# A change to a kernel

A Trainium2 kernel in Tile for eight cores. Each change is traced through the code before it is run; then its result is given, and at the end why.

## The inputs

From the reference program:

~~~python
D_MODEL = 1024
BATCH = 1
SEQ = 512
DEPTH = 1
N_HEADS = 8
HEAD_DIM = 64
ATTN_WIDTH = N_HEADS * HEAD_DIM
MOBA_BLOCK = 256
MOBA_TOPK = 3
Q_CHUNK = 128
POOL_WINDOWS = (2, 4, 8, 16)
N_POOL_GROUPS = len(POOL_WINDOWS)
POOL_WIDTH = D_MODEL // 2
POOL_GROUP_IN = POOL_WIDTH // N_POOL_GROUPS
POOL_GROUP_OUT = D_MODEL // N_POOL_GROUPS
N_BRANCHES = 2
IN_PROJ_WIDTH = 3 * ATTN_WIDTH + POOL_WIDTH + N_BRANCHES * D_MODEL
N_EXPERT_GROUPS = 4
EXPERTS_PER_GROUP = 8
N_EXPERTS = N_EXPERT_GROUPS * EXPERTS_PER_GROUP
TOP_K_INNER = 2
EXPERT_HIDDEN = 256
N_ADA = 6
EPS = 1e-6
kernel_name = "hybrid_moba_pool_hiermoe_adaln"
_drawn_inputs = setup_float32
def setup_float32(seed: int = 0) -> dict:
    key = jax.random.key(0)
    ks = jax.random.split(key, 24)
    f32 = jnp.float32
    L, D = DEPTH, D_MODEL
    def nrm(k, shape, s):
        return jax.random.normal(k, shape, f32) * s
    return {
        "x": nrm(ks[0], (BATCH, SEQ, D), 1.0),
        "c": nrm(ks[1], (BATCH, D), 1.0),
        "w_ada": nrm(ks[2], (L, D, N_ADA * D), 0.5 * D ** -0.5),
        "b_ada": nrm(ks[3], (L, N_ADA * D), 0.01),
        "norm1": 1.0 + nrm(ks[4], (L, D), 0.05),
        "w_in": nrm(ks[5], (L, D, IN_PROJ_WIDTH), D ** -0.5),
        "q_norm": 1.0 + nrm(ks[6], (L, HEAD_DIM), 0.05),
        "k_norm": 1.0 + nrm(ks[7], (L, HEAD_DIM), 0.05),
        "w_attn_up": nrm(ks[8], (L, ATTN_WIDTH, D), ATTN_WIDTH ** -0.5),
        "w_pool": nrm(ks[9], (L, N_POOL_GROUPS, POOL_GROUP_IN, POOL_GROUP_OUT), POOL_GROUP_IN ** -0.5),
        "pool_scale": 1.0 + nrm(ks[10], (L, D), 0.1),
        "w_out": nrm(ks[11], (L, D, D), D ** -0.5),
        "norm2": 1.0 + nrm(ks[12], (L, D), 0.05),
        "w_router_g": nrm(ks[13], (L, D, N_EXPERT_GROUPS), D ** -0.5),
        "b_router_g": nrm(ks[14], (L, N_EXPERT_GROUPS), 0.01),
        "w_router_e": nrm(ks[15], (L, D, N_EXPERTS), D ** -0.5),
        "b_router_e": nrm(ks[16], (L, N_EXPERTS), 0.01),
        "w1": nrm(ks[17], (L, N_EXPERT_GROUPS, EXPERTS_PER_GROUP, D, EXPERT_HIDDEN), D ** -0.5),
        "w3": nrm(ks[18], (L, N_EXPERT_GROUPS, EXPERTS_PER_GROUP, D, EXPERT_HIDDEN), D ** -0.5),
        "w2": nrm(ks[19], (L, N_EXPERT_GROUPS, EXPERTS_PER_GROUP, EXPERT_HIDDEN, D), EXPERT_HIDDEN ** -0.5),
    }
def setup_float32(seed=0):
    import zlib
    import numpy as np
    out = dict(_drawn_inputs(seed))
    spreads = {}
    factors = {'b_ada': 4.5,
     'norm1': 5.324,
     'q_norm': 8.0,
     'k_norm': 8.0,
     'pool_scale': 3.319,
     'norm2': 3.939,
     'b_router_g': 8.0,
     'b_router_e': 8.0}
    for name, (base, spread) in spreads.items():
        noise = np.random.default_rng([zlib.crc32(name.encode()), seed]).standard_normal(out[name].shape)
        drawn = base * np.exp(spread * noise) if base else spread * noise
        out[name] = __import__('jax').numpy.asarray(drawn.astype(out[name].dtype))
    for name, factor in factors.items():
        out[name] = (out[name] * factor).astype(out[name].dtype)
    return out
def setup_inputs():
    return {k: jnp.asarray(v).astype(jnp.bfloat16) for k, v in setup_float32(0).items()}
~~~

## The kernel

This version passes the check below.

~~~python
import numpy as np
import ml_dtypes
from concourse import mybir
import concourse.bass as bass
F = mybir.dt.float32
BF = mybir.dt.bfloat16
FR = mybir.dt.float32r
H = mybir.dt.float16
ET = mybir.EngineType
U32 = mybir.dt.uint32
ALU = mybir.AluOpType
ACT = mybir.ActivationFunctionType
AX = mybir.AxisListType
ALL = [list(range(8))]
EIGHT = ("core_a", "core_b", "hbm")
EPS = 1e-6
NEG = -1e30
def input_shard_spec():
    grp = ("core_a", "core_b")
    return {
        "w_ada": (None, EIGHT, None),
        "c": (None, EIGHT),
        "w_pool": (None, grp, None, "hbm"),
        "w1": (None, grp, "hbm", None, None),
        "w3": (None, grp, "hbm", None, None),
        "w2": (None, grp, "hbm", None, None),
    }
def _consts():
    p = np.arange(128)
    cb = np.zeros((128, 768), np.float32)
    cb[:, 0:128] = np.eye(128)
    cb[:, 128:256] = np.where(p[None, :] > p[:, None], NEG, 0.0)
    for r in range(12):
        cb[r, 256 + r] = cb[12 + r, 256 + r] = 1.0
    for r in range(16):
        cb[r, 288 + r] = cb[16 + r, 288 + r] = 1.0
    cb[:, 384:512] = (p[:, None] % 64) < (p[None, :] % 64)
    cb[:, 512:576] = np.arange(64)[None, :] + 1
    cb[:, 640:768] = 1.0
    cf = np.zeros((128, 512 + 32 + 8), np.float32)
    cf[:, 0:512] = np.arange(512)[None, :]
    cf[:, 512:544] = np.arange(32)[None, :]
    cf[:, 544:552] = 64 * np.arange(8)[None, :] + (p[:, None] % 64)
    tab = np.zeros((8, 24), np.float32)
    for i in range(8):
        g = i // 2
        w = 2 ** (g + 1)
        tab[i, 0:4] = [1.0 if j <= g else 0.0 for j in range(4)]
        tab[i, 4] = 1.0 / w
        tab[i, 8:24] = 1.0 / np.minimum(np.arange(16) + 1, w)
    return cb.astype(ml_dtypes.bfloat16), cf, tab
def kernel(tc, ins, outs):
    nc = tc.nc
    cbn, cfn, tabn = _consts()
    cb_d = nc.inline_tensor(cbn, name="kc_cb")
    cf_d = nc.inline_tensor(cfn, name="kc_cf")
    tab_d = nc.inline_tensor(tabn, name="kc_tab")
    with tc.sbuf_pool(name="sb", bufs=1) as sb, tc.psum_pool(name="ps", bufs=8) as pp, \
            tc.sbuf_pool(name="mx", bufs=1) as mxp:
        _body(tc, ins, outs, sb, pp, mxp, cb_d, cf_d, tab_d)
def _body(tc, ins, outs, sb, pp, mxp, cb_d, cf_d, tab_d):
    nc = tc.nc
    V, S, G, T, SY = nc.vector, nc.scalar, nc.gpsimd, nc.tensor, nc.sync
    out = outs[0]
    HAND = {ET.PE, ET.Activation, ET.DVE, ET.SP}
    def st(shape, dt, name, **kw):
        return sb.tile(shape, dt, name=name, **kw)
    def after(a, b):
        tc.add_manual_dep(a.ins, b.ins.name,
                          mybir.DependencyInfo(mybir.DependencyClass.Sync, mybir.DependencyReason.DATA), reason="pace")
    def bank(shape=(128, 512), dt=F, name="bank"):
        return pp.tile(list(shape), dt, name=name, tag="b")
    def bcast(dst, src, pattern, n=None):
        kw = {"repeat": pattern} if " S p" not in pattern.split("->")[0] and "S" not in pattern.split("->")[0] else {"rearrange": pattern}
        with tc.collective(replica_groups=ALL, shared_outs=[dst], sems=1) as cc:
            (recv,) = cc.sems
            inc = cc.remote_dma_broadcast_einops(dst, src, remote_sem=recv, **kw)
            cc.wait_inc(recv, inc, acquire=[dst])
    def warm(n, src, first=None):
        d = bank(name="warm")
        for i in range(n):
            m = T.matmul(d[:], src[:, 0:128], src[:, 0:512], start=True, stop=True)
            if first is not None and i == 0:
                after(m, first)
    ROW = [128, 8, 64]
    with tc.manual_schedule(engines=HAND):
        _early(**locals())
def _early(tc, ins, outs, sb, pp, mxp, cb_d, cf_d, tab_d, nc, V, S, G, T, SY, out, HAND, st, after, bank, bcast, ROW, warm):
    ea = tc.sbuf_pool(name="ea", bufs=1)
    eap = ea.__enter__()
    e1 = tc.sbuf_pool(name="e1", bufs=1)
    e1p = e1.__enter__()
    def et(shape, dt, name, **kw):
        return eap.tile(shape, dt, name=name, **kw)
    S.preload_act_table_set("natural_log_exp_and_others")
    vecs = et([128, 128], BF, "vecs")
    V.memset(vecs[:], 0.0)
    ccol = st([128, 1], BF, "ccol")
    SY.dma_start(out=ccol[:], in_=ins["c"][0, :].rearrange("(p o) -> p o", o=1))
    wada = e1p.tile([128, 6144], BF, name="wada")
    SY.dma_start(out=wada[:, 0:1024], in_=ins["w_ada"][0, :, 0:1024])
    SY.dma_start(out=wada[:, 1024:2048], in_=ins["w_ada"][0, :, 1024:2048])
    cb = st([128, 768], BF, "cb")
    SY.dma_start(out=cb[:, 0:128], in_=cb_d[:, 0:128])
    xt = e1p.tile([128, 4, 1024], BF, name="xt")
    for i in range(4):
        SY.dma_start(out=xt[:, i, :], in_=ins["x"][0, i * 128:(i + 1) * 128, :])
    G.dma_start(out=vecs[0:48, :], in_=ins["b_ada"][0, :].rearrange("(a b) -> a b", b=128))
    G.dma_start(out=vecs[48:56, :], in_=ins["norm1"][0, :].rearrange("(a b) -> a b", b=128))
    G.dma_start(out=vecs[56:64, :], in_=ins["norm2"][0, :].rearrange("(a b) -> a b", b=128))
    G.dma_start(out=vecs[64:65, 0:64], in_=ins["q_norm"][:, :])
    G.dma_start(out=vecs[64:65, 64:128], in_=ins["k_norm"][:, :])
    G.dma_start(out=cb[:, 128:768], in_=cb_d[:, 128:768])
    ident = cb[:, 0:128]
    maskS = cb[:, 128:256]
    sel24 = cb[0:24, 256:268]
    sel32 = cb[0:32, 288:304]
    onesb = cb[:, 640:768]
    pid = SY.partition_id()
    p2 = pid >> 1
    epsc = st([128, 1], F, "epsc")
    V.memset(epsc[:], EPS)
    onesf = et([128, 128], F, "onesf")
    V.memset(onesf[:], 1.0)
    hb = et([128, 128], F, "hb")
    V.memset(hb[:], 0.0)
    V.memset(hb[0:64, 0:64], 1.0 / 64)
    V.memset(hb[64:128, 64:128], 1.0 / 64)
    onesH = et([128, 128], FR, "onesH")
    ones1 = st([128, 2], FR, "ones1")
    V.tensor_copy(onesH[:], hb[:])
    V.tensor_copy(ones1[:], onesf[:, 0:2])
    p32 = et([128, 528], F, "p32")
    sa = et([128, 528], F, "sa")
    sbt = et([128, 528], F, "sbt")
    for z0 in (p32, sa, sbt):
        V.memset(z0[:, 0:16], 0.0)
    th = st([128, 1], F, "th")
    S.activation(th[:], ccol[:], ACT.Exp, scale=-1.0)
    V.tensor_scalar(th[:], th[:], 1.0, None, op0=ALU.add)
    V.reciprocal(th[:], th[:])
    ca = st([128, 1], F, "ca")
    V.tensor_tensor(ca[:], th[:], ccol[:], op=ALU.mult)
    chl = st([128, 2], BF, "chl")
    V.tensor_copy(chl[:, 0:1], ca[:])
    V.tensor_tensor(chl[:, 1:2], ca[:], chl[:, 0:1], op=ALU.subtract)
    mod = st([128, 48], F, "mod")
    def ada_mm(c0, c1, nm):
        n = c1 - c0
        ps = bank((128, n, 2), F, "adaps")
        for j in range(n):
            T.matmul(ps[:, j, :], wada[:, (c0 + j) * 128:(c0 + j + 1) * 128], chl[:], start=True, stop=True)
        return st([128, 8, n], F, "evm" + nm), ps
    def ada_send(every, ps, nm):
        n = every.shape[2]
        part = st([128, n], F, "part" + nm)
        red = V.tensor_reduce(part[:], ps[:], axis=AX.X, op=ALU.add)
        bcast(every[:], part[:], "R p f -> S p R f")
        return red
    def ada_recv(every, c0, c1):
        V.tensor_reduce(mod[:, c0:c1], every[:].rearrange("p r f -> p f r"), axis=AX.X, op=ALU.add)
        V.tensor_tensor(mod[:, c0:c1], mod[:, c0:c1], badaT[:, c0:c1], op=ALU.add)
    eva, adaa = ada_mm(0, 16, "a")
    reda = ada_send(eva, adaa, "a")
    win = et([128, 8, 576], BF, "win")
    wi = ins["w_in"]
    def load_win(off, idx, n, o):
        return SY.dma_start(out=win[:, :, o:o + n], in_=wi[0, :, bass.ds(idx * n + off, n)].rearrange("(k p) n -> p k n", p=128))
    after(load_win(0, pid, 64, 0), reda)
    load_win(512, pid, 64, 64)
    load_win(1024, pid, 64, 128)
    load_win(1536, p2, 128, 192)
    tab = st([128, 24], F, "tab")
    SY.dma_start(out=tab[:], in_=tab_d[bass.ds(pid, 1), :].broadcast_to([128, 24]))
    wpl = st([128, 128], BF, "wpl")
    SY.dma_start(out=wpl[:], in_=ins["w_pool"][0, 0, :, :])
    psb = st([128, 1], BF, "psb")
    SY.dma_start(out=psb[:], in_=ins["pool_scale"][0, bass.ds(pid * 128, 128)].rearrange("(p o) -> p o", o=1))
    xo = e1p.tile([64, 1024], BF, name="xo")
    SY.dma_start(out=xo[:], in_=ins["x"][0, bass.ds(pid * 64, 64), :])
    for i in range(4):
        SY.dma_start(out=wada[:, 2048 + i * 1024:3072 + i * 1024], in_=ins["w_ada"][0, :, 2048 + i * 1024:3072 + i * 1024])
    load_win(2048, pid, 128, 320)
    load_win(3072, pid, 128, 448)
    wup = mxp.tile([128, 8, 1024], BF, name="wup", offset=0)
    upv = ins["w_attn_up"][0, :, :].rearrange("(h d) n -> d h n", d=64)
    for i in range(8):
        SY.dma_start(out=wup[0:64, i, :], in_=upv[:, i, :])
    wr = st([128, 8, 40], BF, "wr")
    br = st([1, 40], BF, "br")
    V.memset(wr[:], 0.0)
    V.memset(br[:], -3e38)
    SY.dma_start(out=wr[:, :, 0:4], in_=ins["w_router_g"][0, :, :].rearrange("(k p) n -> p k n", p=128))
    SY.dma_start(out=wr[:, :, 8:40], in_=ins["w_router_e"][0, :, :].rearrange("(k p) n -> p k n", p=128))
    SY.dma_start(out=br[:, 0:4], in_=ins["b_router_g"][:, :])
    SY.dma_start(out=br[:, 8:40], in_=ins["b_router_e"][:, :])
    wout = mxp.tile([128, 8, 1024], BF, name="wout", offset=16384)
    wov = ins["w_out"][0, :, :].rearrange("(k p) n -> p k n", p=128)
    for i in range(8):
        for h in range(2):
            SY.dma_start(out=wout[:, i, 512 * h:512 * h + 512], in_=wov[:, i, 512 * h:512 * h + 512])
    cf = st([128, 552], F, "cf")
    SY.dma_start(out=cf[:], in_=cf_d[:, :])
    xps = [bank((128, 2, 512), BF, "xp") for _ in range(4)]
    warm(2, wada)
    for i in range(4):
        for k in range(8):
            T.transpose(xps[k // 2][:, k % 2, i * 128:(i + 1) * 128], xt[:, i, k * 128:(k + 1) * 128], ident)
        if i == 2:
            vps = bank((128, 128), BF, "vps")
            T.transpose(vps[:], vecs[:], ident)
    warm(4, xt[:, 0, :])
    ssq = st([128, 4], F, "ssq")
    junk = e1p.tile([128, 1024], BF, name="junk")
    junk2 = e1p.tile([128, 1024], BF, name="junk2")
    S.activation(junk[:], xt[:, 0, :], ACT.Square, accum_out=ssq[:, 0:1])
    S.activation(junk[:], xt[:, 1, :], ACT.Square, accum_out=ssq[:, 1:2])
    V.scalar_tensor_tensor(junk2[:], xt[:, 2, :], 1.0, xt[:, 2, :], op0=ALU.mult, op1=ALU.mult, accum_out=ssq[:, 2:3])
    S.activation(junk[:], xt[:, 3, :], ACT.Square, accum_out=ssq[:, 3:4])
    vt = st([128, 96], F, "vt")
    V.tensor_copy(vt[:], vps[:, 0:96])
    badaT, n1T, n2T = vt[:, 0:48], vt[:, 48:56], vt[:, 56:64]
    gain = st([128, 1], F, "gain")
    V.tensor_scalar(gain[0:64, :], vt[0:64, 64:65], 0.125, None, op0=ALU.mult)
    V.tensor_copy(gain[64:128, :], vt[64:128, 64:65])
    ada_recv(eva, 0, 16)
    A1 = st([128, 8], F, "A1")
    V.scalar_tensor_tensor(A1[:], mod[:, 8:16], 1.0, n1T, op0=ALU.add, op1=ALU.mult)
    hh = et([128, 8, 512], BF, "hh")
    hl = et([128, 8, 512], BF, "hl")
    B1 = st([128, 8, 2], BF, "B1")
    rc = st([128, 12], F, "rc")
    rc2 = st([128, 2, 12], BF, "rc2")
    lnr = st([128, 4], F, "lnr")
    qk = bank(name="qk")
    pz = bank(name="pz")
    zbp = None
    rcT = et([24, 128], BF, "rcT")
    rsb = et([128, 512], F, "rsb")
    rib = et([128, 512], F, "rib")
    zb = st([128, 4], F, "zb")
    def zcol(ps, o, k, parts):
        for h in parts:
            T.matmul(ps[:], win[:, k, o:o + 128], h[:, k, :], start=(k == 0 and h is hh), stop=(k == 7 and h is hl),
                     skip_group_check=True)
    def zshift(g, o, n):
        for k in range(8):
            T.matmul(zbp[0:n, g, :], win[:, k, o:o + n], B1[:, k, :], start=(k == 0), stop=(k == 7))
        V.tensor_reduce(zb[0:n, g:g + 1], zbp[0:n, g, :], axis=AX.X, op=ALU.add)
    def rows(dst, r0):
        for i in range(4):
            T.matmul(dst[:, i * 128:(i + 1) * 128], sel24[:, r0 + i:r0 + i + 1].to_broadcast([24, 128]), rcT[:], start=True, stop=True)
    vz = bank((128, 4, 64), F, "vz")
    ORD = (0, 2, 4, 6, 1, 3, 5, 7)
    def vcol(k):
        for h in (hh, hl):
            for i in range(4):
                T.matmul(vz[:, i, :], h[:, k, i * 128:(i + 1) * 128], win[:, k, 128:192], start=(k == 0 and i == 0 and h is hh),
                         stop=(k == 7 and h is hl), skip_group_check=True)
    def hi(ps, o, k):
        T.matmul(ps[:], win[:, k, o:o + 128], hh[:, k, :], start=(k == 0), stop=False, skip_group_check=True)
    def lo(ps, o, k):
        T.matmul(ps[:], win[:, k, o:o + 128], hl[:, k, :], start=False, stop=(k == 7), skip_group_check=True)
    for ki, k in enumerate(ORD):
        xk = xps[k // 2][:, k % 2, :]
        S.activation(hh[:, k, :], xk, ACT.Copy, scale=A1[:, k:k + 1])
        if ki in (2, 5):
            xf = et([128, 512], F, "xf%d" % ki)
            S.activation(xf[:], xk, ACT.Copy, scale=A1[:, k:k + 1])
            G.tensor_tensor(hl[:, k, :], xf[:], hh[:, k, :], op=ALU.subtract)
        else:
            V.scalar_tensor_tensor(hl[:, k, :], xk, A1[:, k:k + 1], hh[:, k, :], op0=ALU.mult, op1=ALU.subtract)
        hi(qk, 0, k)
        if ki > 0:
            lo(qk, 0, ORD[ki - 1])
        if 2 < ki < 7:
            vcol(ORD[ki - 3])
        if 4 < ki < 7:
            hi(pz, 192, ORD[ki - 5])
        if ki == 6:
            S.copy(rcT[:], rps[:])
        if ki == 3:
            S.activation(lnr[:], ssq[:], ACT.Ln, scale=1.0 / 1024, bias=epsc[:, 0:1])
            S.activation(rc[:, 0:4], lnr[:], ACT.Exp, scale=-0.5)
            S.activation(rc[:, 4:8], lnr[:], ACT.Exp, scale=0.5)
            V.tensor_copy(B1[:, :, 0:1], mod[:, 0:8].unsqueeze(2))
            V.tensor_tensor(B1[:, :, 1:2], mod[:, 0:8].unsqueeze(2), B1[:, :, 0:1], op=ALU.subtract)
            V.tensor_scalar(rc[:, 8:12], ssq[:], EPS / 1024, EPS * EPS, op0=ALU.mult, op1=ALU.add)
            V.tensor_copy(rc2[:, 0, :], rc[:])
            V.tensor_tensor(rc2[:, 1, :], rc[:], rc2[:, 0, :], op=ALU.subtract)
        if ki == 5:
            rps = bank((24, 128), BF, "rps")
            T.transpose(rps[:], rc2[:].rearrange("p a b -> p (a b)"), ident)
    zbp = bank((128, 4, 2), F, "zbp")
    for k in range(8):
        T.matmul(zbp[:, 0, :], win[:, k, 0:128], B1[:, k, :], start=(k == 0), stop=(k == 7))
    V.tensor_reduce(zb[:, 0:1], zbp[:, 0, :], axis=AX.X, op=ALU.add)
    rbp = bank(name="rbp")
    rows(rbp, 4)
    S.copy(rib[:], rbp[:])
    vcol(ORD[4])
    vcol(ORD[5])
    lo(qk, 0, 7)
    qf = et([128, 512], F, "qf")
    qsq = et([128, 512], FR, "qsq")
    rq = et([128, 512], F, "rq")
    qkn = et([128, 512], F, "qkn")
    Lq = et([128, 512], BF, "Lq")
    K1 = et([128, 512], BF, "K1")
    K2 = et([128, 512], BF, "K2")
    vx = et([128, 4, 64], FR, "vx")
    C = [slice(0, 256), slice(256, 512)]
    msq = [bank((128, 256), F, "msq") for _ in range(2)]
    for a in range(2):
        V.scalar_tensor_tensor(qf[:, C[a]], rib[:, C[a]], zb[:, 0:1], qk[:, C[a]], op0=ALU.mult, op1=ALU.add)
        S.activation(qsq[:, C[a]], qf[:, C[a]], ACT.Square)
    def msqmm(a):
        for i in range(2):
            T.matmul(msq[a][:, i * 128:(i + 1) * 128], sel24[:, 8 + 2 * a + i:9 + 2 * a + i].to_broadcast([24, 128]), rcT[:],
                     start=(i == 0), stop=False, skip_group_check=True)
        T.matmul(msq[a][:], onesH[:], qsq[:, C[a]], start=False, stop=True, skip_group_check=True)
    def qnorm(a):
        c = C[a]
        S.activation(rq[:, c], msq[a][:], ACT.Ln)
        S.activation(rq[:, c], rq[:, c], ACT.Exp, scale=-0.5)
        V.scalar_tensor_tensor(qkn[:, c], qf[:, c], gain[:, 0:1], rq[:, c], op0=ALU.mult, op1=ALU.mult)
    def qhi(a):
        c = C[a]
        S.copy(K1[64:128, c], qkn[64:128, c])
        S.copy(Lq[0:64, c], qkn[0:64, c])
        return G.tensor_copy(K1[0:64, c], qkn[64:128, c])
    def qlo(a):
        c = C[a]
        V.tensor_tensor(K2[64:128, c], qkn[64:128, c], K1[64:128, c], op=ALU.subtract)
        V.tensor_tensor(Lq[64:128, c], qkn[0:64, c], Lq[0:64, c], op=ALU.subtract)
        V.tensor_copy(K2[0:64, c], K2[64:128, c])
    rbp2 = bank(name="rbp2")
    vcol(ORD[6])
    vcol(ORD[7])
    rows(rbp2, 0)
    S.copy(rsb[:], rbp2[:])
    evb, adab = ada_mm(16, 48, "b")
    msqmm(0)
    msqmm(1)
    for k in ORD[2:]:
        hi(pz, 192, k)
    for k in range(8):
        lo(pz, 192, k)
    ada_send(evb, adab, "b")
    qnorm(0)
    qnorm(1)
    qhi(0)
    qlo(0)
    kc = qhi(1)
    for i in range(4):
        S.activation(vx[:, i, :], vz[:, i, :], ACT.Copy, scale=rc[:, i:i + 1])
    for i in range(8):
        after(G.tensor_copy(wup[64:128, i, :], wup[0:64, i, :]), kc)
    qlo(1)
    V.tensor_tensor(p32[:, 16:528], pz[:], rsb[:], op=ALU.mult)
    mneg = st([128, 4], F, "mneg")
    den = st([128, 4], F, "den")
    rden = st([128, 4], F, "rden")
    diag = et([128, 4, 128], F, "diag")
    P = et([128, 1280], F, "P")
    POFF = [0, 128, 384, 768]
    pT = [et([128, 384], FR, "pT0"), et([128, 512], FR, "pT1"), et([128, 384], FR, "pT2")]
    PT = {(0, 0): (0, 0), (0, 1): (0, 128), (1, 1): (0, 256), (0, 2): (1, 0), (0, 3): (1, 128), (1, 2): (1, 256), (1, 3): (1, 384),
          (2, 2): (2, 0), (2, 3): (2, 128), (3, 3): (2, 256)}
    at = et([128, 512], BF, "at")
    sps = {}
    def score(i):
        n = 128 * (i + 1)
        ps = sps[i] = bank((128, n), F, "sp")
        T.matmul(ps[:], Lq[:, i * 128:n], K1[:, 0:n], start=True, stop=False)
        T.matmul(ps[:], Lq[:, i * 128:n], K2[:, 0:n], start=False, stop=False)
        T.matmul(ps[:, i * 128:n], ident, maskS, start=False, stop=True)
    def softmax(i):
        n = 128 * (i + 1)
        V.reduce_max(mneg[:, i:i + 1], sps[i][:], axis=AX.X, negate=True)
        S.activation(P[:, POFF[i]:POFF[i] + n], sps[i][:], ACT.Exp, bias=mneg[:, i:i + 1], accum_out=den[:, i:i + 1])
    def recip(i):
        V.reciprocal(rden[:, i:i + 1], den[:, i:i + 1])
        V.tensor_scalar(diag[:, i, :], ident, rden[:, i:i + 1], None, op0=ALU.mult)
    tps = {}
    def turn(i):
        for j in range(i + 1):
            g, c0 = PT[(j, i)]
            if g not in tps:
                tps[g] = bank((128, (384, 512, 384)[g]), F, "tp")
            T.matmul(tps[g][:, c0:c0 + 128], P[:, POFF[i] + 128 * j:POFF[i] + 128 * j + 128], diag[:, i, :], start=True, stop=True)
    avs = {}
    def weigh(a):
        av = avs[a] = bank((64, 256), F, "av")
        n = 2 * a + 2
        for j in range(n):
            lo = max(128 * j, 256 * a)
            g, c0 = PT[(j, lo // 128)]
            w = 256 * a + 256 - lo
            T.matmul(av[:, 256 - w:256], vx[:, j, :], pT[g][:, c0:c0 + w], start=(j == 0), stop=(j == n - 1))
    def attend(a):
        S.activation(at[0:64, C[a]], avs[a][:], ACT.Identity, bias=zb[0:64, 1:2])
        return V.scalar_tensor_tensor(at[64:128, C[a]], avs[a][:], zb[0:64, 1:2], at[0:64, C[a]], op0=ALU.add, op1=ALU.subtract)
    pool_bufs = [p32, sa, sbt, sa, sbt]
    def pool_step(j):
        sh = 1 << j
        V.scalar_tensor_tensor(pool_bufs[j + 1][:, 16:528], pool_bufs[j][:, 16 - sh:528 - sh], tab[:, j:j + 1], pool_bufs[j][:, 16:528],
                               op0=ALU.mult, op1=ALU.add)
    pl = et([128, 512], F, "pl")
    plh = et([128, 512], BF, "plh")
    pll = et([128, 512], BF, "pll")
    def pool_end():
        V.scalar_tensor_tensor(pl[:, 16:512], sbt[:, 32:528], tab[:, 4:5], p32[:, 32:528], op0=ALU.mult, op1=ALU.subtract)
        V.tensor_tensor(pl[:, 0:16], sbt[:, 16:32], tab[:, 8:24], op=ALU.mult)
        V.tensor_tensor(pl[:, 0:16], pl[:, 0:16], p32[:, 16:32], op=ALU.subtract)
    gpre = et([128, 2, 512], F, "gpre")
    gsend = st([128, 2, 512], F, "gsend")
    gpz = bank(name="gpz")
    def gate_lin(q, ps, bias):
        V.tensor_tensor(gpre[:, q, :], ps[:], rsb[:], op=ALU.mult)
        V.tensor_scalar(gpre[:, q, :], gpre[:, q, :], bias, -80.0, op0=ALU.add, op1=ALU.max)
    def gate_exp(q, dst):
        S.activation(gpre[:, q, :], gpre[:, q, :], ACT.Exp, scale=-1.0)
        S.activation(gpre[:, q, :], gpre[:, q, :], ACT.Ln, bias=1.0)
        S.activation(dst, gpre[:, q, :], ACT.Exp, scale=-1.0)
    score(0)
    score(1)
    softmax(0)
    softmax(1)
    ada_recv(evb, 16, 48)
    g1 = mod[:, 16:24]
    A2 = st([128, 8], F, "A2")
    V.scalar_tensor_tensor(A2[:], mod[:, 32:40], 1.0, n2T, op0=ALU.add, op1=ALU.mult)
    B2s = st([128, 8, 2], BF, "B2s")
    V.tensor_copy(B2s[:, :, 0:1], mod[:, 24:32].unsqueeze(2))
    V.tensor_tensor(B2s[:, :, 1:2], mod[:, 24:32].unsqueeze(2), B2s[:, :, 0:1], op=ALU.subtract)
    m2 = st([128, 2, 2, 8], BF, "m2")
    V.tensor_copy(m2[:, :, 0, :], B2s[:].rearrange("p k q -> p q k"))
    V.tensor_copy(m2[:, 0, 1, :], mod[:, 40:48])
    V.tensor_tensor(m2[:, 1, 1, :], mod[:, 40:48], m2[:, 0, 1, :], op=ALU.subtract)
    gaz = bank(name="gaz")
    for k in range(2):
        zcol(gaz, 320, k, (hh, hl))
    score(2)
    score(3)
    softmax(2)
    softmax(3)
    recip(0)
    recip(1)
    for k in range(2, 8):
        zcol(gaz, 320, k, (hh, hl))
    for g, o, n in ((1, 128, 64), (2, 320, 128), (3, 448, 128)):
        for k in range(8):
            T.matmul(zbp[0:n, g, :], win[:, k, o:o + n], B1[:, k, :], start=(k == 0), stop=(k == 7))
    pool_step(0)
    for g, n in ((1, 64), (2, 128), (3, 128)):
        V.tensor_reduce(zb[0:n, g:g + 1], zbp[0:n, g, :], axis=AX.X, op=ALU.add)
    gate_lin(0, gaz, zb[:, 2:3])
    for k in range(4):
        zcol(gpz, 448, k, (hh, hl))
    turn(0)
    turn(1)
    S.copy(pT[0][:], tps[0][:])
    gate_exp(0, gsend[:, 0, :])
    recip(2)
    recip(3)
    pool_step(1)
    pool_step(2)
    pool_step(3)
    pool_end()
    S.copy(plh[:], pl[:])
    V.tensor_tensor(pll[:], pl[:], plh[:], op=ALU.subtract)
    for k in range(4, 8):
        zcol(gpz, 448, k, (hh, hl))
    gate_lin(1, gpz, zb[:, 3:4])
    turn(2)
    turn(3)
    weigh(0)
    psc = st([128, 1], F, "psc")
    V.tensor_copy(psc[:], psb[:])
    S.activation(gpre[:, 1, :], gpre[:, 1, :], ACT.Exp, scale=-1.0)
    S.copy(pT[1][:], tps[1][:])
    S.activation(gpre[:, 1, :], gpre[:, 1, :], ACT.Ln, bias=1.0)
    V.tensor_copy(pT[2][:], tps[2][:])
    bp = bank(name="bp")
    T.matmul(bp[:], wpl[:], plh[:], start=True, stop=False)
    T.matmul(bp[:], wpl[:], pll[:], start=False, stop=True)
    weigh(1)
    S.activation(gpre[:, 1, :], gpre[:, 1, :], ACT.Exp, scale=-1.0)
    attend(0)
    at_done = attend(1)
    V.scalar_tensor_tensor(gsend[:, 1, :], bp[:], psc[:, 0:1], gpre[:, 1, :], op0=ALU.mult, op1=ALU.mult)
    xops = bank((128, 8, 64), BF, "xops")
    for k in range(8):
        T.transpose(xops[:, k, :], xo[:, k * 128:(k + 1) * 128], ident[0:64, 0:64])
    xoT = st(ROW, F, "xoT")
    S.copy(xoT[:], xops[:])
    m2p = bank((32, 128), BF, "m2p")
    T.transpose(m2p[:], m2[:].rearrange("p a b c -> p (a b c)"), ident)
    m2T = st([32, 128], BF, "m2T")
    V.tensor_copy(m2T[:], m2p[:])
    arecv = st([128, 8, 64], BF, "arecv")
    grecv = st([128, 8, 2, 64], F, "grecv")
    with tc.collective(replica_groups=ALL, shared_outs=[arecv[:], grecv[:]], sems=2) as cc:
        inca = cc.remote_dma_broadcast_einops(arecv[:], at[:], remote_sem=cc.sems[0], rearrange="R p (S t) -> S p R t")
        incg = cc.remote_dma_broadcast_einops(grecv[:], gsend[:], remote_sem=cc.sems[1], rearrange="R p g (S t) -> S p R g t")
        cc.wait_inc(cc.sems[0], inca, acquire=[arecv[:]])
        cc.wait_inc(cc.sems[1], incg, acquire=[grecv[:]])
    brp = bank((128, 40), F, "brp")
    for k in range(8):
        for q in range(2):
            T.matmul(brp[:], B2s[:, k, q:q + 1].to_broadcast([128, 128]), wr[:, k, :], start=(k == 0 and q == 0), stop=False)
    T.matmul(brp[:], onesb[0:1, :], br[:], start=False, stop=True)
    brow = st([128, 40], F, "brow")
    V.tensor_copy(brow[:], brp[:])
    g2r = st([128, 2, 512], F, "g2r")
    b2r = st([128, 512], F, "b2r")
    bps = bank(name="b2ps")
    for hf in range(2):
        for c in range(4):
            r = hf * 4 + c
            T.matmul(bps[hf * 64:hf * 64 + 64, c * 128:(c + 1) * 128], sel32[:, r:r + 1].to_broadcast([32, 64]), m2T[:], start=True, stop=True)
    S.copy(b2r[:], bps[:])
    for hf in range(2):
        gps = bank(name="gps")
        for c in range(4):
            r = 8 + hf * 4 + c
            T.matmul(gps[:, c * 128:(c + 1) * 128], sel32[:, r:r + 1].to_broadcast([32, 128]), m2T[:], start=True, stop=True)
        S.copy(g2r[:, hf, :], gps[:])
    e1.__exit__(None, None, None)
    la = tc.sbuf_pool(name="la", bufs=1, reuse_waits="tile")
    lap = la.__enter__()
    def lt(shape, dt, name, **kw):
        return lap.tile(shape, dt, name=name, **kw)
    w13 = [(lt if e > 1 else st)([128, 2, 8, 256], BF, "w13_%d" % e) for e in range(4)]
    w2 = [(lt if e > 1 else st)([128, 2, 1024], BF, "w2_%d" % e) for e in range(4)]
    for e in range(4):
        for q, nm in enumerate(("w1", "w3")):
            for h in range(4):
                ld = SY.dma_start(out=w13[e][:, q, 2 * h:2 * h + 2], in_=ins[nm][0, 0, e, 256 * h:256 * h + 256, :].rearrange("(k p) n -> p k n", p=128))
                if e == 2 and q == h == 0:
                    after(ld, at_done)
        for h in range(4):
            SY.dma_start(out=w2[e][:, h // 2, 512 * (h % 2):512 * (h % 2) + 512], in_=ins["w2"][0, 0, e, 128 * (h // 2):128 * (h // 2) + 128, 512 * (h % 2):512 * (h % 2) + 512])
    _late(**locals())
    la.__exit__(None, None, None)
    ea.__exit__(None, None, None)
def _late(mxp, nc, tc, V, S, G, T, SY, out, st, lt, after, bank, bcast, ROW, ident, onesb, ones1, cb, cf, wup, wout, wr, epsc,
          arecv, grecv, xoT, g1, A2, brow, g2r, b2r, w13, w2, warm, **_):
    tri2 = cb[:, 384:512]
    iota1 = cb[:, 512:576]
    iota512 = cf[:, 0:512]
    iota32 = cf[:, 512:544]
    iota4 = cf[:, 512:516]
    tokid = cf[:, 544:552]
    bap = [bank((128, 2, 64), F, "bap") for _ in range(4)]
    mg = st(ROW, F, "mg")
    mh = st(ROW, BF, "mh")
    ml = st(ROW, BF, "ml")
    x2 = st(ROW, F, "x2")
    xa = st(ROW, F, "xa")
    x2h = st(ROW, BF, "x2h")
    x2l = st(ROW, BF, "x2l")
    sq2 = st([128, 8, 2, 64], FR, "sq2")
    h2h = st(ROW, BF, "h2h")
    h2l = st(ROW, BF, "h2l")
    PAIR = [slice(2 * m, 2 * m + 2) for m in range(4)]
    for n in range(8):
        for r in range(8):
            T.matmul(bap[n // 2][:, n % 2, :], wup[:, r, n * 128:(n + 1) * 128], arecv[:, r, :], start=(r == 0), stop=(r == 7))
    def mlo(m):
        c = PAIR[m]
        G.tensor_tensor(ml[:, c], mg[:, c], mh[:, c], op=ALU.subtract)
    for m in range(4):
        c = PAIR[m]
        V.tensor_tensor(mg[:, c], bap[m][:], grecv[:, c, 0, :], op=ALU.mult)
        V.tensor_tensor(mg[:, c], mg[:, c], grecv[:, c, 1, :], op=ALU.add)
        S.copy(mh[:, c], mg[:, c])
        if m:
            mlo(m - 1)
    mlo(3)
    mo = [bank((128, 2, 64), F, "mo") for _ in range(4)]
    def proj(n, k):
        for w in (mh, ml):
            T.matmul(mo[n // 2][:, n % 2, :], wout[:, k, n * 128:(n + 1) * 128], w[:, k, :],
                     start=(n % 2 == 0 and k == 0 and w is mh), stop=(k == 7 and w is ml), skip_group_check=True)
    for m in range(2):
        for n in range(8):
            for k in (2 * m, 2 * m + 1):
                proj(n, k)
    for m in range(4):
        c = PAIR[m]
        for n in (2 * m, 2 * m + 1):
            for k in range(4, 8):
                proj(n, k)
        for n in (2 * m, 2 * m + 1):
            V.scalar_tensor_tensor(x2[:, n, :], mo[m][:, n % 2, :], g1[:, n:n + 1], xoT[:, n, :], op0=ALU.mult, op1=ALU.add)
        V.tensor_tensor(xa[:, c], x2[:, c], A2[:, c].unsqueeze(2).to_broadcast([128, 2, 64]), op=ALU.mult)
        S.copy(h2h[:, c], xa[:, c])
        S.activation(sq2[:, c], x2[:, c].unsqueeze(2).to_broadcast([128, 2, 2, 64]), ACT.Square)
        G.tensor_tensor(h2l[:, c], xa[:, c], h2h[:, c], op=ALU.subtract)
    warm(4, wout[:, 0, :])
    ms2 = bank((128, 2), F, "ms2")
    lp = bank((128, 40), F, "lp")
    htp = bank((128, 512), BF, "htp")
    for m in range(4):
        for k in (2 * m, 2 * m + 1):
            T.matmul(ms2[:], sq2[:, k].rearrange("p a b -> p (a b)"), ones1[:, 0:2], start=(k == 0), stop=(k == 7))
        for k in (2 * m, 2 * m + 1):
            dh, j = k // 4, k % 4
            T.transpose(htp[dh * 64:dh * 64 + 64, j * 128:(j + 1) * 128], h2h[:, k, :], ident)
        for k in (2 * m, 2 * m + 1):
            for hf in (0, 64):
                for w in (h2h, h2l):
                    T.matmul(lp[hf:hf + 64, :], w[:, k, :], wr[:, k, :], start=(k == 0 and w is h2h), stop=(k == 7 and w is h2l),
                             skip_group_check=True)
    warm(12, wout[:, 0, :])
    rs2 = st([128, 1], F, "rs2")
    S.activation(rs2[:], ms2[:, 0:1], ACT.Ln, scale=1.0 / 1024, bias=epsc[:, 0:1])
    S.activation(rs2[:], rs2[:], ACT.Exp, scale=-0.5)
    ht = st([128, 512], BF, "ht")
    V.scalar_tensor_tensor(ht[:], htp[:], rs2[:, 0:1], b2r[:], op0=ALU.mult, op1=ALU.add)
    hg = mxp.tile([128, 8, 512], BF, name="hg", offset=0)
    lg = st([128, 40], F, "lg")
    V.scalar_tensor_tensor(lg[:], lp[:], rs2[:, 0:1], brow[:], op0=ALU.mult, op1=ALU.add)
    gl = lg[:, 0:8]
    g8 = st([128, 8], F, "g8")
    V.max(out=g8[:], in_=gl)
    gi = st([128, 8], U32, "gi")
    V.max_index(out=gi[:], in_max=g8[:], in_values=gl)
    gif = st([128, 1], F, "gif")
    V.tensor_copy(gif[:], gi[:, 0:1])
    gneg = st([128, 1], F, "gneg")
    V.tensor_scalar(gneg[:], g8[:, 0:1], -1.0, None, op0=ALU.mult)
    gex = st([128, 4], F, "gex")
    gsum = st([128, 1], F, "gsum")
    S.activation(gex[:], lg[:, 0:4], ACT.Exp, bias=gneg[:, 0:1], accum_out=gsum[:])
    pen = st([128, 4], F, "pen")
    V.tensor_scalar(pen[:], iota4, gif[:, 0:1], 1.0, op0=ALU.is_equal, op1=ALU.subtract)
    el = st([128, 4, 8], F, "el")
    V.scalar_tensor_tensor(el[:], pen[:].unsqueeze(2).to_broadcast([128, 4, 8]), 1e30,
                           lg[:, 8:40].rearrange("p (a b) -> p a b", a=4), op0=ALU.mult, op1=ALU.add)
    e8 = st([128, 8], F, "e8")
    elf = el[:].rearrange("p a b -> p (a b)")
    V.max(out=e8[:], in_=elf)
    eneg = st([128, 1], F, "eneg")
    V.tensor_scalar(eneg[:], e8[:, 0:1], -1.0, None, op0=ALU.mult)
    ex = st([128, 1], F, "ex")
    S.activation(ex[:], e8[:, 1:2], ACT.Exp, bias=eneg[:, 0:1])
    S.preload_act_table_set("exp_and_others")
    ei = st([128, 8], U32, "ei")
    V.max_index(out=ei[:], in_max=e8[:], in_values=elf)
    eif = st([128, 2], F, "eif")
    V.tensor_copy(eif[:], ei[:, 0:2])
    w12 = st([128, 2], F, "w12")
    V.scalar_tensor_tensor(w12[:, 0:1], ex[:], 1.0, gsum[:], op0=ALU.add, op1=ALU.mult)
    V.reciprocal(w12[:, 0:1], w12[:, 0:1])
    V.tensor_tensor(w12[:, 1:2], w12[:, 0:1], ex[:], op=ALU.mult)
    cm = st([128, 32], F, "cm")
    cm2 = st([128, 32], F, "cm2")
    cm_first = V.tensor_scalar(cm[:], iota32, eif[:, 0:1], w12[:, 0:1], op0=ALU.is_equal, op1=ALU.mult)
    V.tensor_scalar(cm2[:], iota32, eif[:, 1:2], w12[:, 1:2], op0=ALU.is_equal, op1=ALU.mult)
    V.tensor_tensor(cm[:], cm[:], cm2[:], op=ALU.add)
    cg = st([128, 8, 4], F, "cg")
    with tc.collective(replica_groups=ALL, shared_outs=[hg[:], cg[:]], sems=2) as cc:
        inch = cc.remote_dma_broadcast_einops(hg[:], ht[:], remote_sem=cc.sems[0], repeat="R p f -> S p R f")
        incc = cc.remote_dma_broadcast_einops(cg[:], cm[:], remote_sem=cc.sems[1], rearrange="R p (S e) -> S p R e")
        cc.wait_inc(cc.sems[1], incc, acquire=[cg[:]])
        cc.wait_inc(cc.sems[0], inch, acquire=[hg[:]])
    ind = st([128, 8, 4], BF, "ind")
    V.tensor_scalar(ind[:], cg[:], 0.0, None, op0=ALU.is_gt)
    posp = bank((128, 8, 4), F, "posp")
    T.matmul(posp[:], tri2[0:64, :], ind[0:64], start=True, stop=False)
    for r in range(7):
        T.matmul(posp[:, r + 1:8, :], onesb[0:64, :], ind[0:64, r:r + 1, :].to_broadcast([64, 7 - r, 4]),
                 start=False, stop=(r == 6))
    pos = st([128, 8, 4], BF, "pos")
    V.scalar_tensor_tensor(pos[:], posp[:], 1.0, ind[:], op0=ALU.add, op1=ALU.mult)
    oh = mxp.tile([128, 2, 8, 2, 64], BF, name="oh", offset=28672)
    gb = [[bank((128, 4, 128), F, "gb") for _ in range(2)] for _ in range(2)]
    xg = mxp.tile([128, 2, 8, 128], BF, name="xg", offset=24576)
    val = st([128, 8, 5], H, "val")
    for pr in range(2):
        for r in range(8):
            V.tensor_tensor(oh[:, pr, r], pos[:, r, 2 * pr:2 * pr + 2].unsqueeze(2).to_broadcast([128, 2, 64]),
                            iota1.unsqueeze(1).to_broadcast([128, 2, 64]), op=ALU.is_equal)
    for pr in range(2):
        for r in range(8):
            for j in range(4):
                for dh in range(2):
                    T.matmul(gb[pr][dh][:, j, :], hg[dh * 64:dh * 64 + 64, r, j * 128:(j + 1) * 128],
                             oh[dh * 64:dh * 64 + 64, pr, r].rearrange("p a b -> p (a b)"), start=(r == 0 and j == 0), stop=(r == 7),
                             skip_group_check=True)
        V.tensor_copy(xg[:, pr, 0:4, :], gb[pr][0][:])
        S.copy(xg[:, pr, 4:8, :], gb[pr][1][:])
        if pr == 0:
            V.tensor_copy(val[:, :, 0:4], cg[:])
            V.tensor_copy(val[:, :, 4:5], tokid.unsqueeze(2))
    hid = lt([128, 4, 2, 64], BF, "hid")
    y = lt([128, 2, 2, 512], BF, "y")
    def down(pr):
        yp = [bank(name="yp"), bank(name="yp")]
        for hf in range(2):
            for fc in range(2):
                for q in range(2):
                    e = 2 * pr + q
                    T.matmul(yp[hf][q * 64:q * 64 + 64, :], hid[:, e, fc, :], w2[e][:, fc, hf * 512:(hf + 1) * 512],
                             start=(fc == 0), stop=(fc == 1))
        for c in range(2):
            for hf in range(2):
                f = slice(c * 256, c * 256 + 256)
                V.tensor_tensor(y[:, pr, hf, f], yp[hf][:, f], g2r[:, hf, f], op=ALU.mult)
    def up(e):
        ab = bank((128, 2, 2, 64), F, "ab")
        for m in range(2):
            for fc in range(2):
                for k in range(8):
                    T.matmul(ab[:, m, fc, :], w13[e][:, m, k, fc * 128:(fc + 1) * 128], xg[:, e // 2, k, e % 2 * 64:e % 2 * 64 + 64],
                             start=(k == 0), stop=(k == 7))
        tt = st([128, 2, 64], F, "tt%d" % e)
        S.activation(tt[:], ab[:, 0], ACT.Tanh, scale=0.5)
        V.scalar_tensor_tensor(tt[:], tt[:], 1.0, ab[:, 0], op0=ALU.add, op1=ALU.mult)
        V.tensor_tensor(hid[:, e], tt[:], ab[:, 1], op=ALU.mult)
    up(0)
    up(1)
    slp = bank((128, 2, 5), F, "slp")
    for pr in range(2):
        for r in range(8):
            T.matmul(slp[:, pr, :], oh[0:64, pr, r].rearrange("p a b -> p (a b)"), val[0:64, r, :],
                     start=(r == 0), stop=(r == 7))
    sl = st([128, 2, 2], F, "sl")
    for pr in range(2):
        V.tensor_copy(sl[:, pr, 0:1], slp[:, pr, 4:5])
        for q in range(2):
            V.tensor_scalar(sl[q * 64:q * 64 + 64, pr, 1:2], slp[q * 64:q * 64 + 64, pr, 2 * pr + q:2 * pr + q + 1],
                            0.5, None, op0=ALU.mult)
    sm = lt([128, 2, 512], BF, "sm")
    for pr in range(2):
        V.tensor_scalar(sm[:, pr, :], iota512, sl[:, pr, 0:1], sl[:, pr, 1:2], op0=ALU.is_equal, op1=ALU.mult)
    S.copy(x2h[:], x2[:])
    G.tensor_tensor(x2l[:], x2[:], x2h[:], op=ALU.subtract)
    up(2)
    down(0)
    up(3)
    down(1)
    part = [mxp.tile([128, 8, 256], BF, name="part%d" % c, offset=16384 + 4096 * c) for c in range(2)]
    precv = [mxp.tile([128, 8, 256], BF, name="precv%d" % c, offset=8192 + 4096 * c) for c in range(2)]
    og = [mxp.tile([128, 8, 256], BF, name="og%d" % c, offset=24576 + 4096 * c) for c in range(2)]
    o = [st([128, 256], BF, "o%d" % c) for c in range(2)]
    fin = [None, None]
    ov = out[0, :, :].rearrange("(r t) (h f) -> h t r f", r=8, h=2)
    with tc.collective(replica_groups=ALL, shared_outs=[t[:] for t in precv + og], sems=4) as cc:
        sems = cc.sems
        for c in range(2):
            for s2 in range(4):
                op = bank((128, 2, 256), F, "op")
                for q in range(2):
                    s = 2 * s2 + q
                    for pr in range(2):
                        for dh in range(2):
                            T.matmul(op[dh * 64:dh * 64 + 64, q, :], sm[:, pr, s * 64:(s + 1) * 64], y[:, pr, dh, c * 256:(c + 1) * 256],
                                     start=(pr == 0), stop=(pr == 1))
                (S.copy if s2 % 2 else V.tensor_copy)(part[c][:, 2 * s2:2 * s2 + 2, :], op[:])
            inc = cc.remote_dma_broadcast_einops(precv[c][:], part[c][:], remote_sem=sems[c], rearrange="R p S f -> S p R f")
        for c in range(2):
            cc.wait_inc(sems[c], inc, acquire=[precv[c][:]])
            fin = bank((128, 256), F, "fin")
            for j in range(2):
                for w in (x2h, x2l):
                    for dh in range(2):
                        T.matmul(fin[dh * 64:dh * 64 + 64, j * 128:(j + 1) * 128], w[:, dh * 4 + 2 * c + j, :], ident,
                                 start=(j == 0 and w is x2h), stop=False, skip_group_check=True)
            for r in range(8):
                T.matmul(fin[:], ident, precv[c][:, r, :], start=False, stop=(r == 7), skip_group_check=True)
            V.tensor_copy(o[c][:, 0:128], fin[:, 0:128])
            S.copy(o[c][:, 128:256], fin[:, 128:256])
            inc2 = cc.remote_dma_broadcast_einops(og[c][:], o[c][:], remote_sem=sems[2 + c], repeat="R p f -> S p R f")
        for c in range(2):
            cc.wait_inc(sems[2 + c], inc2, acquire=[og[c][:]])
    for c in range(2):
        SY.dma_start(out=ov[0][:, :, c * 256:(c + 1) * 256], in_=og[c][0:64])
        S.dma_start(out=ov[1][:, :, c * 256:(c + 1) * 256], in_=og[c][64:128])
~~~

## The check

Each version is built for the chip and then run in the instruction-level simulator with its race detector on. The run must end, and the outputs must be finite and agree with the reference within bounds. A version can fail by a data race, a semaphore race, a deadlock, NaN or inf, wrong values, a read of memory that it has not written, or a refusal by the build. The simulator fills memory that was never written with NaN and refuses most reads of bytes that still belong to an earlier tile. Tile gives a tile its slot at its first write; tiles of one tag take their slots in the order in which the code first writes them, while other ready work may be reordered; a deadlock over slots is found when the kernel is built. The race detector takes semaphore waits and drains, with what follows from them, as order. Queue order serves between TensorE's matmuls and transposes, except in the row-tile case below; on another engine it does not order a compute instruction's write after an earlier compute instruction's read, whatever the distance. It also counts as data races, when nothing orders them, two engines on one PSUM bank and 32-partition quadrant, reads included; two matmuls from different row tiles of one tiling mode into one bank and quadrant; and two Pool instructions in which different Q7 cores both read or both write the same 16 partitions, the cores being counted from each operand's start partition. A wait on an engine's compute instruction covers its earlier compute instructions. Most reads of SBUF or PSUM bytes last written under another tensor's name are refused, padding included.

## Change 1, to the kernel above

~~~diff
--- before.py
+++ after.py
@@ -45,7 +45,7 @@
     for i in range(8):
         g = i // 2
         w = 2 ** (g + 1)
-        tab[i, 0:4] = [1.0 if j <= g else 0.0 for j in range(4)]
+        tab[i, 0:1] = np.array([16 - w], np.int32).view(np.float32)
         tab[i, 4] = 1.0 / w
         tab[i, 8:24] = 1.0 / np.minimum(np.arange(16) + 1, w)
     return cb.astype(ml_dtypes.bfloat16), cf, tab
@@ -131,10 +131,8 @@
     V.tensor_copy(onesH[:], hb[:])
     V.tensor_copy(ones1[:], onesf[:, 0:2])
     p32 = et([128, 528], F, "p32")
-    sa = et([128, 528], F, "sa")
     sbt = et([128, 528], F, "sbt")
-    for z0 in (p32, sa, sbt):
-        V.memset(z0[:, 0:16], 0.0)
+    V.memset(p32[:, 0:16], 0.0)
     th = st([128, 1], F, "th")
     S.activation(th[:], ccol[:], ACT.Exp, scale=-1.0)
     V.tensor_scalar(th[:], th[:], 1.0, None, op0=ALU.add)
@@ -347,8 +345,10 @@
     for k in range(8):
         lo(pz, 192, k)
     ada_send(evb, adab, "b")
+    lag = nc.values_load(tab[0:1, 0:1].bitcast(mybir.dt.int32), engines=(ET.DVE,), min_val=0, max_val=14)
     qnorm(0)
     qnorm(1)
+    S.preload_act_table_set("exp_and_others")
     qhi(0)
     qlo(0)
     kc = qhi(1)
@@ -401,14 +401,11 @@
     def attend(a):
         S.activation(at[0:64, C[a]], avs[a][:], ACT.Identity, bias=zb[0:64, 1:2])
         return V.scalar_tensor_tensor(at[64:128, C[a]], avs[a][:], zb[0:64, 1:2], at[0:64, C[a]], op0=ALU.add, op1=ALU.subtract)
-    pool_bufs = [p32, sa, sbt, sa, sbt]
-    def pool_step(j):
-        sh = 1 << j
-        V.scalar_tensor_tensor(pool_bufs[j + 1][:, 16:528], pool_bufs[j][:, 16 - sh:528 - sh], tab[:, j:j + 1], pool_bufs[j][:, 16:528],
-                               op0=ALU.mult, op1=ALU.add)
     pl = et([128, 512], F, "pl")
     plh = et([128, 512], BF, "plh")
     pll = et([128, 512], BF, "pll")
+    def pool_sum():
+        V.tensor_tensor_scan(sbt[:, 16:528], p32[:, 16:528], p32[:, bass.ds(lag, 512)], 0.0, op0=ALU.add, op1=ALU.subtract)
     def pool_end():
         V.scalar_tensor_tensor(pl[:, 16:512], sbt[:, 32:528], tab[:, 4:5], p32[:, 32:528], op0=ALU.mult, op1=ALU.subtract)
         V.tensor_tensor(pl[:, 0:16], sbt[:, 16:32], tab[:, 8:24], op=ALU.mult)
@@ -416,19 +413,18 @@
     gpre = et([128, 2, 512], F, "gpre")
     gsend = st([128, 2, 512], F, "gsend")
     gpz = bank(name="gpz")
-    def gate_lin(q, ps, bias):
+    zbh = st([128, 2], F, "zbh")
+    def gate_lin(q, ps):
         V.tensor_tensor(gpre[:, q, :], ps[:], rsb[:], op=ALU.mult)
-        V.tensor_scalar(gpre[:, q, :], gpre[:, q, :], bias, -80.0, op0=ALU.add, op1=ALU.max)
-    def gate_exp(q, dst):
-        S.activation(gpre[:, q, :], gpre[:, q, :], ACT.Exp, scale=-1.0)
-        S.activation(gpre[:, q, :], gpre[:, q, :], ACT.Ln, bias=1.0)
-        S.activation(dst, gpre[:, q, :], ACT.Exp, scale=-1.0)
+    def gate_tanh(q, dst):
+        S.activation(dst, gpre[:, q, :], ACT.Tanh, scale=0.5, bias=zbh[:, q:q + 1])
     score(0)
     score(1)
     softmax(0)
     softmax(1)
     ada_recv(evb, 16, 48)
-    g1 = mod[:, 16:24]
+    g1 = st([128, 8], F, "g1")
+    V.tensor_scalar(g1[:], mod[:, 16:24], 0.5, None, op0=ALU.mult)
     A2 = st([128, 8], F, "A2")
     V.scalar_tensor_tensor(A2[:], mod[:, 32:40], 1.0, n2T, op0=ALU.add, op1=ALU.mult)
     B2s = st([128, 8, 2], BF, "B2s")
@@ -441,55 +437,54 @@
     gaz = bank(name="gaz")
     for k in range(2):
         zcol(gaz, 320, k, (hh, hl))
+    for g, o, n in ((1, 128, 64), (2, 320, 128), (3, 448, 128)):
+        for k in range(8):
+            T.matmul(zbp[0:n, g, :], win[:, k, o:o + n], B1[:, k, :], start=(k == 0), stop=(k == 7))
     score(2)
     score(3)
     softmax(2)
     softmax(3)
+    for g, n in ((1, 64), (2, 128), (3, 128)):
+        V.tensor_reduce(zb[0:n, g:g + 1], zbp[0:n, g, :], axis=AX.X, op=ALU.add)
     recip(0)
     recip(1)
     for k in range(2, 8):
         zcol(gaz, 320, k, (hh, hl))
-    for g, o, n in ((1, 128, 64), (2, 320, 128), (3, 448, 128)):
-        for k in range(8):
-            T.matmul(zbp[0:n, g, :], win[:, k, o:o + n], B1[:, k, :], start=(k == 0), stop=(k == 7))
-    pool_step(0)
-    for g, n in ((1, 64), (2, 128), (3, 128)):
-        V.tensor_reduce(zb[0:n, g:g + 1], zbp[0:n, g, :], axis=AX.X, op=ALU.add)
-    gate_lin(0, gaz, zb[:, 2:3])
+    pool_sum()
+    pool_end()
+    S.copy(plh[:], pl[:])
+    V.tensor_scalar(zbh[:], zb[:, 2:4], 0.5, None, op0=ALU.mult)
+    gate_lin(0, gaz)
     for k in range(4):
         zcol(gpz, 448, k, (hh, hl))
     turn(0)
     turn(1)
     S.copy(pT[0][:], tps[0][:])
-    gate_exp(0, gsend[:, 0, :])
+    gate_tanh(0, gsend[:, 0, :])
     recip(2)
     recip(3)
-    pool_step(1)
-    pool_step(2)
-    pool_step(3)
-    pool_end()
-    S.copy(plh[:], pl[:])
     V.tensor_tensor(pll[:], pl[:], plh[:], op=ALU.subtract)
     for k in range(4, 8):
         zcol(gpz, 448, k, (hh, hl))
-    gate_lin(1, gpz, zb[:, 3:4])
+    gate_lin(1, gpz)
     turn(2)
     turn(3)
     weigh(0)
     psc = st([128, 1], F, "psc")
     V.tensor_copy(psc[:], psb[:])
-    S.activation(gpre[:, 1, :], gpre[:, 1, :], ACT.Exp, scale=-1.0)
     S.copy(pT[1][:], tps[1][:])
-    S.activation(gpre[:, 1, :], gpre[:, 1, :], ACT.Ln, bias=1.0)
+    gate_tanh(1, gpre[:, 1, :])
+    S.preload_act_table_set("natural_log_exp_and_others")
     V.tensor_copy(pT[2][:], tps[2][:])
     bp = bank(name="bp")
     T.matmul(bp[:], wpl[:], plh[:], start=True, stop=False)
     T.matmul(bp[:], wpl[:], pll[:], start=False, stop=True)
     weigh(1)
-    S.activation(gpre[:, 1, :], gpre[:, 1, :], ACT.Exp, scale=-1.0)
+    bpe = et([128, 512], F, "bpe")
+    S.activation(bpe[:], bp[:], ACT.Copy, scale=psc[:, 0:1])
     attend(0)
     at_done = attend(1)
-    V.scalar_tensor_tensor(gsend[:, 1, :], bp[:], psc[:, 0:1], gpre[:, 1, :], op0=ALU.mult, op1=ALU.mult)
+    V.scalar_tensor_tensor(gsend[:, 1, :], gpre[:, 1, :], 1.0, bpe[:], op0=ALU.add, op1=ALU.mult)
     xops = bank((128, 8, 64), BF, "xops")
     for k in range(8):
         T.transpose(xops[:, k, :], xo[:, k * 128:(k + 1) * 128], ident[0:64, 0:64])
@@ -573,7 +568,7 @@
         G.tensor_tensor(ml[:, c], mg[:, c], mh[:, c], op=ALU.subtract)
     for m in range(4):
         c = PAIR[m]
-        V.tensor_tensor(mg[:, c], bap[m][:], grecv[:, c, 0, :], op=ALU.mult)
+        V.scalar_tensor_tensor(mg[:, c], grecv[:, c, 0, :], 1.0, bap[m][:], op0=ALU.add, op1=ALU.mult)
         V.tensor_tensor(mg[:, c], mg[:, c], grecv[:, c, 1, :], op=ALU.add)
         S.copy(mh[:, c], mg[:, c])
         if m:
~~~

### Trace

1. The diff, hunk by hunk.
 - `_consts`: `tab[i, 0:1]` now holds the int32 bits of `16 - w`; columns 1 to 3 become zero.
 - Setup: `sa` goes, and only `p32[:, 0:16]` is zeroed.
 - After `ada_send(evb, adab, "b")`: `lag` is loaded from `tab` for DVE. After `qnorm(1)`, set `exp_and_others` is preloaded.
 - Four `pool_step` calls become one `tensor_tensor_scan` into `sbt[:, 16:528]`.
 - Gates: tanh with bias `zbh` (new, [128,2]) replaces Exp/Ln/Exp, and the -80 clamp goes.
 - `g1` becomes a tile holding half of `mod[:, 16:24]`.
 - The `zbp` matmuls for g = 1..3 move before `score(2)`; their reduces move before `recip(0)`. The pool work moves before `gate_lin(0)`.
 - `natural_log_exp_and_others` is preloaded again after `gate_tanh(1)`. `bpe` (new, in `ea`) takes `bp * psc`. `gsend[:, 1]` becomes `(gpre + 1) * bpe`.
 - `_late`: `mg` becomes `(grecv0 + 1) * bap`.

2. The lag constant. For cores 0, 2, 4 and 6, `w` is 2, 4, 8, 16, so the integers are 14, 12, 8 and 0. The view is float32 assigned into a float32 array, so the subnormal bits stay. `tab_d[bass.ds(pid, 1), :].broadcast_to([128, 24])` copies the row with no cast, and `bitcast(mybir.dt.int32)` recovers the integer, within the stated 0 to 14. No remaining line reads columns 0 to 3 as floats; `pool_end` reads 4:5 and 8:24.

3. Could the register load precede its bytes, or block DVE? `tab` is filled by an SP DMA behind `after(load_win(0, pid, 64, 0), reda)`. `reda` is a DVE reduction far ahead of the load, so no cycle forms, and Tile derives the wait from the read of `tab`. The only use of `lag` is on DVE, the named engine. The body of `values_load` is not printed.

4. The scan's arithmetic and bounds. At step t it forms (p32[16+t] + previous) - p32[lag+t], with lag + t = 16 - w + t.
 - For w = 2, t = 0: x0 + 0 - p32[14], which is a zero pad, gives x0. At t = 2: x2 + (x0+x1) - p32[16] = x1 + x2. At t = 511: x511 + x510.
 - For w = 16, t = 0 subtracts p32[0]; t = 16 subtracts p32[16] = x0. Both agree with a causal window.
 - The largest read ends at 14 + 512 = 526 of 528.
 The order assumed is op0 between the first input and the state, then op1 with the second input, which is what the operands are arranged for. Rounding over 512 fp32 steps remains far below the bf16 high/low split used downstream.

5. Does anything read unwritten bytes after the memsets shrink? `p32[:, 0:16]` is set and `p32[:, 16:528]` is written by the product of `pz` and `rsb`. `sbt` is read only at 16:32 and 32:528, inside the scan's output. `sa` and `pool_bufs` are named nowhere else. Output and input of the scan are different tiles, and both inputs start at partition 0, so the two-quadrant hazard that the Trainium skill gives for VectorE does not arise.

6. The gate algebra. Sigmoid(z) is half of (1 + tanh(z/2)). `gate_tanh` computes tanh(0.5*gpre + 0.5*zb), since `zbh` is half of `zb[:, 2:4]`; q = 0 selects zb column 2 and q = 1 column 3, matching the former biases. Gate 0 sends tanh, and `mg` starts at (tanh + 1) * bap, twice the old product. Gate 1 sends (tanh + 1) * bp * psc, twice the old value. `mg` is therefore doubled throughout, and its only path is `mh`, `ml`, `mo` and the product with `g1`, which is halved. The factors cancel. Tanh saturates, so dropping the clamp creates no inf.

7. Who writes the new names first? `zbh` follows reduces that fill all 128 rows of columns 2 and 3. Column 1 has only 64 rows written, but `zbh` does not read it. `g1` follows `ada_recv(evb, 16, 48)` and reaches `_late` through `locals()`. `psc` is written before `bpe`. The in-place `gate_tanh(1, gpre[:, 1, :])` uses identical input and output patterns.

8. Are the ACT tables right at every call? Before the first new preload, `qnorm(0)` and `qnorm(1)` have issued their Ln. Between the preloads come Copy, softmax Exp and Tanh; the Trainium skill's page on ScalarE lists tanh beside exp in `exp_and_others`, with copy and identity as filler in every set. After the second preload come Copy, Identity, Square, Ln and Exp, the functions that ran under that set before. No Ln is left between the two. ACT is in `HAND`, so this sequence stays as written.

9. Moved `zbp` work. Groups 1, 2 and 3 each start with `start=True`, clearing the bits of the bank. Does that damage a partial sum? Group 0 finished long before, and each later group closes at k = 7 before the next starts; data are not cleared. The DVE reduces come after all 24 matmuls, ordered by Tile's same-bank dependency, so PE writing and DVE reading do not overlap.

10. PSUM slots under tag "b". Does the new order hold a slot in a cycle? First writes run sp0, sp1, gaz, sp2, sp3, gpz, tp0. `zbp` owned its slot already and is now released earlier, after `softmax(3)`. At sp3 the potentially long holders are only zbp and gaz; the rest are released by reads already queued. `gpz` can wait for sp exps, which need nothing later from PE. `bp` is released by ACT's `bpe` rather than by DVE at the end, again earlier.

11. Cross-engine queues. ACT now runs `plh` before the `pT[0]` copy. `plh` waits for `pool_end` on DVE, which sits behind `recip(0)` and `recip(1)` and the zb reduces. Those need exps 0 and 1, reduce_max 2 and 3, and PE work issued before `score(2)`. PE then needs `diag` from the recips, not `plh`. `gate_tanh(0)` waits for `gate_lin(0)`, which waits for gaz, written by PE before `turn(0)`. `gate_lin(1)` waits behind `pll`, which needs `plh` only. `weigh(0)` needs the `pT[0]` copy. No edge turns back.

12. Operands and space. `bpe` reads PSUM on ACT into SBUF, which is legal. `mg` has one PSUM input, `bap`, so the two-PSUM rule of the Trainium skill's PSUM page is kept. In `ea`, 2112 bytes leave and 2048 arrive; `g1` and `zbh` add at most 32 bytes padded each, so the total does not grow.

13. Weighing. The window sum, factors of two, table order, bank order and queue order all close. The riskiest new access is `p32[:, bass.ds(lag, 512)]`, closed by the bound 14 + 512 = 526 and the two lines writing all 528 columns. The remaining doubt is the unprinted lowering of `values_load` and the scan. The forecast is that the version passes.

Verdict before the run: it passes the check (chance of passing: 83 in 100).

### Result

The version passed the check.

## Why change 1 passed

A near version read memory that it had not written, or went out of bounds:

~~~text
concourse.bass_interp.WorkerFailure: Worker process crashed during simulation: 1 (exit code 1), 2 (exit code 1), 3 (exit code 1), 5 (exit code 1), 6 (exit code 1), 7 (exit code 1), 8 (exit code 1)
Worker 1 raised RuntimeError: Attempt to read data for psum tensor zbp_394 (id: 13) accessed memory that's potentially conflicting with
- xp_239 (line 72, id: 2)
(The other workers' errors are in this exception's `raised`, and on stderr.)
~~~

From that version to this one:

~~~diff
--- before.py
+++ after.py
@@ -438,4 +438,7 @@
     for k in range(2):
         zcol(gaz, 320, k, (hh, hl))
+    for g, o, n in ((1, 128, 64), (2, 320, 128), (3, 448, 128)):
+        for k in range(8):
+            T.matmul(zbp[0:n, g, :], win[:, k, o:o + n], B1[:, k, :], start=(k == 0), stop=(k == 7))
     score(2)
     score(3)
@@ -446,7 +449,4 @@
     recip(0)
     recip(1)
-    for g, o, n in ((1, 128, 64), (2, 320, 128), (3, 448, 128)):
-        for k in range(8):
-            T.matmul(zbp[0:n, g, :], win[:, k, o:o + n], B1[:, k, :], start=(k == 0), stop=(k == 7))
     for k in range(2, 8):
         zcol(gaz, 320, k, (hh, hl))
~~~

The place that could most easily break is the PSUM bank `zbp`. Before the change its matmuls for groups 1 to 3 and the reduces both stood after `recip(1)`, matmuls first. The change pulls the reduces `V.tensor_reduce(zb[0:n, g:g + 1], zbp[0:n, g, :], ...)` up to follow `softmax(3)`. They stay correct because the matmul loop `for g, o, n in ((1, 128, 64), (2, 320, 128), (3, 448, 128))` is pulled up too, ahead of `score(2)`.

The near version differs only in that loop: it stands after `recip(1)`, so the reduces come first in the code. At that point only group 0 of `zbp` had been written. Tile derives an edge from a write the code has already issued, so a read placed before its writer gets no wait for it. The bank still carried bytes of an earlier tile, and the simulator refused: reading `zbp_394` conflicted with `xp_239`, a tile of the same tag "b".

The rule comes from the check's text (most reads of bytes that still belong to an earlier tile are refused) and the message names the pair. Here every column that the reduces read, rows 0 to n of groups 1, 2 and 3, is written by the 24 matmuls before them in the code.

On a chip. No chip run of this version is shown, and a pass in the simulator leaves that open.

The trace in hindsight. The forecast was right. Step 9 decided it: 3 groups of 8 matmuls precede the reduces, though it dwelt on bank conflicts and not on bytes left by an earlier tile.

Step 10's order of first writes holds: `turn(0)` and `turn(1)` both use group 0 of `tps`. Its sentence "At sp3 the potentially long holders are only zbp and gaz; the rest are released by reads already queued" is not exact: sp2 is held there too, since `score(3)` follows `score(2)` directly on PE, before `softmax(2)` can have read sp2. Three held banks of eight leave room, so the conclusion stands.

Step 12 says "2112 bytes leave and 2048 arrive": 528 × 4 = 2112 and 512 × 4 = 2048, correct.

Steps 3 and 13 left `values_load` and the scan's lowering open; the passing run settles both for the simulator.

To carry over. When a change moves the reads of a PSUM tile earlier, check that every matmul writing the columns read has moved ahead of them in the code, since the bank may still hold an earlier tile of the same tag.
